# A change to a kernel

A Trainium2 kernel in raw Bass. Each change is traced through the code before it is run; then its result is given, and at the end why.

## The inputs

From the reference program:

~~~python
D_MODEL = 1024
BATCH = 1
SEQ = 512
DEPTH = 1
DEC_BATCH = 8
DEC_SEQ = 4
PAST_LEN = 4096
PAGE_SIZE = 128
W_POOL = D_MODEL // 2
POOL_WINDOWS = (2, 4, 8, 16)
N_POOL_GROUPS = len(POOL_WINDOWS)
POOL_GC = W_POOL // N_POOL_GROUPS
POOL_HIST = max(POOL_WINDOWS) - 1
W_SGU = D_MODEL // 2
SGU_HEADS = 4
SGU_HC = W_SGU // SGU_HEADS
CHUNK = 128
W_CONV = D_MODEL // 2
CONV_WIDTH = 31
CONV_HIST = CONV_WIDTH - 1
N_BRANCH = 3
IN_COLS = W_POOL + 2 * W_SGU + 2 * W_CONV + N_BRANCH * D_MODEL
N_GROUPS = 4
EXPERTS_PER_GROUP = 8
N_EXPERTS = N_GROUPS * EXPERTS_PER_GROUP
TOP_K_INNER = 2
D_EXPERT = D_MODEL // 2
MOE_BLOCK = 128
EPS = 1e-6
kernel_name = 'hybrid_pool_sgu_conv_hmoe_step'
_drawn_inputs = setup_inputs
def setup_inputs(seed: int = 0) -> dict:
    key = jax.random.key(seed)
    ks = jax.random.split(key, 32)
    f32 = jnp.float32
    def nrm(k, shape, scale):
        return jax.random.normal(k, shape, f32) * scale
    L = DEPTH
    return {
        'x_prompt': nrm(ks[0], (BATCH, SEQ, D_MODEL), 1.0),
        'x_sample': nrm(ks[1], (DEC_BATCH, DEC_SEQ, D_MODEL), 1.0),
        'state_pool': nrm(ks[2], (L, DEC_BATCH, POOL_HIST, W_POOL), 1.0),
        'state_conv': nrm(ks[3], (L, DEC_BATCH, CONV_HIST, W_CONV), 0.5),
        'mix_norm_g': 1.0 + nrm(ks[4], (L, D_MODEL), 0.05),
        'w_in': nrm(ks[5], (L, D_MODEL, IN_COLS), D_MODEL ** -0.5),
        'pool_w': nrm(ks[6], (L, N_POOL_GROUPS, POOL_GC, POOL_GC), POOL_GC ** -0.5),
        'pool_scale': 1.0 + nrm(ks[7], (L, W_POOL), 0.1),
        'sgu_norm_g': 1.0 + nrm(ks[8], (L, W_SGU), 0.05),
        'sgu_norm_b': nrm(ks[9], (L, W_SGU), 0.02),
        'sgu_w': nrm(ks[10], (L, SGU_HEADS, CHUNK, CHUNK), CHUNK ** -0.5),
        'sgu_b': 1.0 + nrm(ks[11], (L, SGU_HEADS, CHUNK), 0.1),
        'conv_w': nrm(ks[12], (L, CONV_WIDTH, W_CONV), CONV_WIDTH ** -0.5),
        'conv_b': nrm(ks[13], (L, W_CONV), 0.02),
        'conv_norm_g': 1.0 + nrm(ks[14], (L, W_CONV), 0.05),
        'conv_norm_b': nrm(ks[15], (L, W_CONV), 0.02),
        'w_branch_pool': nrm(ks[16], (L, W_POOL, D_MODEL), W_POOL ** -0.5),
        'w_branch_sgu': nrm(ks[17], (L, W_SGU, D_MODEL), W_SGU ** -0.5),
        'w_branch_conv': nrm(ks[18], (L, W_CONV, D_MODEL), W_CONV ** -0.5),
        'w_out': nrm(ks[19], (L, D_MODEL, D_MODEL), D_MODEL ** -0.5),
        'ffn_norm_g': 1.0 + nrm(ks[20], (L, D_MODEL), 0.05),
        'w_group': nrm(ks[21], (L, D_MODEL, N_GROUPS), D_MODEL ** -0.5),
        'b_group': nrm(ks[22], (L, N_GROUPS), 0.01),
        'w_router': nrm(ks[23], (L, D_MODEL, N_EXPERTS), D_MODEL ** -0.5),
        'b_router': nrm(ks[24], (L, N_EXPERTS), 0.01),
        'w_gate_e': nrm(ks[25], (L, N_EXPERTS, D_MODEL, D_EXPERT), D_MODEL ** -0.5),
        'w_up_e': nrm(ks[26], (L, N_EXPERTS, D_MODEL, D_EXPERT), D_MODEL ** -0.5),
        'w_down_e': nrm(ks[27], (L, N_EXPERTS, D_EXPERT, D_MODEL), D_EXPERT ** -0.5),
        'final_norm_g': 1.0 + nrm(ks[28], (D_MODEL,), 0.05),
    }
def setup_inputs(seed=0):
    import zlib
    import numpy as np
    out = dict(_drawn_inputs(seed))
    spreads = {}
    factors = {'b_router': 4.28}
    for name, (base, spread) in spreads.items():
        noise = np.random.default_rng([zlib.crc32(name.encode()), seed]).standard_normal(out[name].shape)
        drawn = base * np.exp(spread * noise) if base else spread * noise
        out[name] = __import__('jax').numpy.asarray(drawn.astype(out[name].dtype))
    for name, factor in factors.items():
        out[name] = (out[name] * factor).astype(out[name].dtype)
    return out
~~~

## The kernel

This version passes the check below. Parts that the changes do not touch are left out, as marked.

~~~python
from contextlib import ExitStack
import concourse.bass as bass
import concourse.mybir as mybir
import numpy as np
from concourse.alu_op_type import AluOpType as ALU
F32 = mybir.dt.float32
F32R = mybir.dt.float32r
I32 = mybir.dt.int32
ACT = mybir.ActivationFunctionType
AX = mybir.AxisListType.X
P = 128
D = 1024
KD = D // P
W = 512
KW = W // P
SEQ = 512
NSEQ, STEP = 8, 4
NS = NSEQ * STEP
T = SEQ + NS
HT = T // 2
NCH = SEQ // P + 1
PH, CH = 15, 30
TAPS = 31
WINDOWS = (2, 4, 8, 16)
NG, EPG, NE = 4, 8, 32
DE = 512
CAP = 64
MAXB = T // CAP
NOVF = (2 * T - 1) // CAP
NBLK = NE + NOVF
EPS = 1e-6
OFF = 8192.0
PEXT = PH + SEQ + NSEQ * (PH + STEP)
CEXT = CH + SEQ + NSEQ * (CH + STEP)
IN_COLS = W * 5 + 3 * D
def chunk_rows(c):
    return P if c < NCH - 1 else NS
def _columns(parts):
    at, out = 0, {}
    for name, n in parts:
        out[name] = slice(at, at + n)
        at += n
    return out, at
CONST, NCONST = _columns([
    ("ident", P), ("causal", P), ("before", P), ("ones", P), ("blocks", NS),
    ("expert", NE), ("group_of", NE), ("group", NG), ("place", P), ("block", NBLK), ("token2", NCH),
    ("valid", NCH), ("half", 1), ("steps", MAXB), ("further", NOVF), ("count", NG * 16), ("pad", 1),
])
def shape_constants():
# ... lines 50 to 60 left out
    c[:, CONST["place"]] = p % CAP
    c[:, CONST["block"]] = np.arange(NBLK)
    token = np.arange(NCH)[None, :] * P + p[:, None]
    c[:, CONST["token2"]] = 2 * token
# ... lines 65 to 71 left out
def build(nc, d, out):
    ctx = ExitStack()
    with ctx:
        program(nc, d, out, ctx)
def program(nc, d, out, ctx):
    def sb(name, shape, dt=F32):
        return ctx.enter_context(nc.sbuf_tensor(name, shape, dt))
    def next_place():
        return (nc.sbuf_base + 31) // 32 * 32
    def over(name, shape, dt, tensor_at, first=0):
        return nc.alloc_sbuf_tensor_at(name, shape, dt, offset=tensor_at + 4 * first)
    def sem(name):
        return ctx.enter_context(nc.semaphore(name))
    ctx.enter_context(nc.allow_non_contiguous_dma(reason="block-diagonal corner of the SGU weights"))
    gu0_at = next_place()
    gu0 = sb("gu0", [P, 2, KD, DE])
    ring = sb("ring", [P, 4 * D])
    slot1_at = next_place()
    slot1 = sb("slot1", [P, 12 * D])
    xx_at = next_place()
    xx = sb("xx", [P, 2 * KD * T])
    xh = sb("xh", [P, NCH * D])
    ybr_at = next_place()
    ybr = sb("ybr", [P, 3, KW, T])
    mid_at = next_place()
    mid = sb("mid", [P, 4736])
    cst = sb("cst", [P, NCONST])
    bias_rows = sb("bias_rows", [P, KW, P])
    pool_w = sb("pool_w", [P, KW, P])
    param = sb("param", [P, 160])
    row_a = sb("row_a", [P, T])
    router = sb("router", [P, KD, NG + NE])
    router_b = sb("router_b", [P, NG + NE])
    stat = sb("stat", [P, 112])
    gate_of = sb("gate_of", [P, 2, NCH])
    gidx = sb("gidx", [P, NBLK], I32)
    sidx = sb("sidx", [P, NBLK], I32)
    idx_now = sb("idx_now", [P, 4], I32)
    ovf = sb("ovf", [P, NOVF + 1], I32)
    ps = ctx.enter_context(nc.psum_tensor("ps", [P, 8, 512], F32))
    w_high = [over(f"w_high{s}", [P, KD, 256], F32R, gu0_at, s * 2 * D) for s in range(2)]
    w_low = [over(f"w_low{s}", [P, KD, 256], F32R, gu0_at, (2 + s) * 2 * D) for s in range(2)]
    x_high = over("x_high", [P, KD, T], F32R, xx_at)
    x_low = over("x_low", [P, KD, T], F32R, xx_at, KD * T)
    y_high = [over(f"y_high{b}", [P, KW, T], F32R, slot1_at, q * KW * T) for b, q in enumerate((2, 0, 1))]
    y_low = [over(f"y_low{b}", [P, KW, T], F32R, ybr_at, b * KW * T) for b in range(3)]
    m_high = over("m_high", [P, KD, T], F32R, slot1_at, 12 * D - KD * T)
    m_low = over("m_low", [P, KD, T], F32R, mid_at)
    wring = [ring[:, s * 2 * D:(s + 1) * 2 * D].rearrange("p (k n) -> p k n", k=KD) for s in range(2)]
    gu = [gu0[:], slot1[:, 0:8 * D].rearrange("p (m k f) -> p m k f", m=2, k=KD)]
    dn = [x.rearrange("p (k n) -> p k n", n=D) for x in (ring[:], slot1[:, 8 * D:12 * D])]
    proj = slot1[:, 0:16 * T].rearrange("p (q t) -> p q t", t=T)
    cext = slot1[:, 16 * T:16 * T + KW * CEXT].rearrange("p (q t) -> p q t", t=CEXT)
    step_w = slot1[0:NS, 16 * T + KW * CEXT:][:, 0:KW * NS].rearrange("p (h s) -> p h s", s=NS)
    states = slot1[:, KW * T:KW * T + 4 * W].rearrange("p (q t) -> p q t", t=W)
    x = xh[:].rearrange("p (c n) -> p c n", n=D)
    squares = proj[:, 3 * KW:4 * KW]
    gates = xh[:, 0:4 * T].rearrange("p (q t) -> p q t", t=T)
    tmp = [xh[:, 4 * T + i * PEXT:][:, 0:PEXT] for i in range(2)]
    pool_hist = xh[:, 4 * T + 2 * PEXT:][:, 0:KW * NSEQ * PH].rearrange("p (q t) -> p q t", t=NSEQ * PH)
    xT = xx[:, 0:KD * T].rearrange("p (k t) -> p k t", t=T)
    late_rows = xx[:, KD * T:]
    ffn_row, final_row = (late_rows[:, i * D:(i + 1) * D] for i in range(2))
    pool_d = mid[:, 0:KW * T].rearrange("p (q t) -> p q t", t=T)
    vn = mid[:, KW * T:KW * T + NCH * W].rearrange("p (c n) -> p c n", n=W)
    merged = mid[:, 0:KD * T].rearrange("p (q t) -> p q t", t=T)
    conv_rows = mid[:, 0:2 * W].rearrange("p (a n) -> p a n", n=W)
    pool_rows = mid[:, 2 * W:3 * W]
    sgu_w_rows = mid[:, 3 * W:4 * W].rearrange("p (h s) -> p h s", s=P)
    param_rows = mid[:, 4 * W:4 * W + 2 * P].rearrange("p (a n) -> p a n", n=P)
    junk = mid[:, 4 * W + 2 * P:4 * W + 2 * P + D]
    ya, yb, yc = (ybr[:, n] for n in range(3))
    sgu_rows = ybr[:, 1].rearrange("p q t -> p (q t)")[:, 0:2 * W].rearrange("p (a n) -> p a n", n=W)
    wsT = ybr[:, 1, KW - 1, 0:KW * P].rearrange("p (h t) -> p h t", t=P)
    flat_y = ybr[:].rearrange("p a q t -> p (a q t)")
    xn2 = flat_y[:, 0:NCH * D].rearrange("p (c n) -> p c n", n=D)
    at = [0]
    def scratch(*shape):
        n = int(np.prod(shape))
        v = mid[:, at[0]:at[0] + n]
        at[0] += n
        assert at[0] <= 4736
        if len(shape) == 2:
            v = v.rearrange("p (a b) -> p a b", b=shape[1])
        return v
    flat_x = xx[:, 0:KD * T]
    xg = [flat_x[:, s * 512:(s + 1) * 512] for s in range(2)]
    yo = [flat_x[:, 1024 + s * 512:][:, 0:512] for s in range(2)]
    hid = [flat_x[:, 2048 + s * 256:][:, 0:256] for s in range(2)]
    hT = [flat_x[:, 2560 + s * 256:][:, 0:256].rearrange("p (c m) -> p c m", c=2) for s in range(2)]
    sig = [flat_x[:, 3072 + s * 256:][:, 0:256] for s in range(2)]
    xgT = [flat_y[:, 5120 + s * 512:][:, 0:512].rearrange("p (c m) -> p c m", c=4) for s in range(2)]
    const = {k: cst[:, v] for k, v in CONST.items()}
    ident = const["ident"]
    MG, PSC, CB, CG, CNB, TAP = 0, 8, 12, 16, 20, 24
    xn2_dram = nc.dram_tensor("xn2_rows", (T, D), F32, kind="Internal").ap()
    y_dram = nc.dram_tensor("expert_rows", (T * 2 * 2, W), F32, kind="Internal").ap()
    def slot(r):
        return ps[:, 2 * r:2 * r + 2, 0:HT]
    def slot_flat(r, n=T):
        return ps[:, 2 * r:2 * r + 2, :].rearrange("p b n -> p (b n)")[:, 0:n]
    def halves(v):
        return v.rearrange("p (b n) -> p b n", b=2)
    def y_place(c):
        if c < 4:
            return gu0[:].rearrange("p m k f -> p (m k f)")[:, c * 2 * D:(c + 1) * 2 * D]
        return slot1[:, 0:2 * D]
    def halves_at(t, q):
        return t[:, bass.ds(q, 1)].rearrange("p a (b n) -> p (a b) n", b=2)
    logits = scratch(NCH, NG + NE)
    group_exp = scratch(NCH, NG)
    cand = scratch(NCH, NE)
    masked = scratch(NCH, NE)
    one_hot = [scratch(NCH, NE) for _ in range(2)]
    chosen_mask = scratch(NCH, NE)
    rank = scratch(NCH, NE)
    before_chunk = scratch(NCH + 1, NE)
    small = scratch(40, NCH)
    pair_exp = small[:, 0]
    at_place = [scratch(NCH, P) for _ in range(2)]
    in_block = [late_rows[:, 2 * D + i * NCH * 2 * NBLK:][:, 0:NCH * 2 * NBLK].rearrange("p (c n) -> p c n", c=NCH)
                for i in range(2)]
    junk_h = bias_rows[:].rearrange("p h t -> p (h t)")
    further = scratch(4, NE)
    compare = scratch(NE, MAXB)
    compare_e = scratch(NOVF, NE)
    at_further = scratch(1, NOVF)[:, 0]
    cand_b = scratch(NCH, NBLK)
    by_step = scratch(NCH, MAXB)
    x_loaded = sem("x_loaded")
# ... lines 202 to 204 left out
    late_loaded = sem("late_loaded")
    norm_rows_loaded = sem("norm_rows_loaded")
    high_ready = sem("high_ready")
    low_ready = sem("low_ready")
# ... lines 209 to 212 left out
    product = sem("product")
# ... lines 214 to 243 left out
    xn2_done = sem("xn2_done")
    xn2_stored = sem("xn2_stored")
    logits_in = sem("logits_in")
    exp_in = sem("exp_in")
    exp_done = sem("exp_done")
    chosen = sem("chosen")
    tables_in = sem("tables_in")
    routed = sem("routed")
    states_stored = sem("states_stored")
    outs_stored = sem("outs_stored")
    gu_loaded = [sem(f"gu_loaded{s}") for s in range(2)]
    dn_loaded = [sem(f"dn_loaded{s}") for s in range(2)]
    xg_loaded = [sem(f"xg_loaded{s}") for s in range(2)]
    waits_met = sem("waits_met")
    scattered = [sem(f"scattered{s}") for s in range(2)]
    xg_turned = sem("xg_turned")
    xgT_ready = sem("xgT_ready")
    gu_done = sem("gu_done")
    sig_ready = sem("sig_ready")
    hid_ready = sem("hid_ready")
    hid_turned = sem("hid_turned")
    hT_ready = sem("hT_ready")
    dn_done = sem("dn_done")
    yo_ready = sem("yo_ready")
    gather_idx = [sem(f"gather_idx{s}") for s in range(2)]
# ... lines 269 to 276 left out
    N_SETUP = 12
    A_SETUP, D_SETUP = KD + 2, KD + 2
    N_PROJ, A_PROJ = N_SETUP + 16, A_SETUP + 16
    N_V, A_V = N_PROJ + NCH, A_PROJ + NCH
    N_G0, A_G0 = N_V + 4, A_V + 4
    N_S, A_S, D_S = N_G0 + 11, A_G0 + 2 + KW, D_SETUP + 5 + KW
    NJ = D // (2 * P)
    N_D1, A_D1, D_D1 = N_S + 8 * (NJ - 1), A_S + 4 * (NJ - 1), D_S + 4 * (NJ - 1)
    N_D2, D_D2 = N_D1 + 6, D_D1 + 6
    N_B, A_B, D_B = N_D2 + 16, A_D1 + 8, D_D2 + 8
    N_O, D_O = N_B + 2 * NCH, D_B + 2 * NCH
    N_T, A_T, D_T = N_O + KD, A_B + KD // 2, D_O + KD // 2
    N_L, D_L = N_T + 1, D_T + 1
    w_in = d["w_in"][0]
    proj_cols = [3 * W, 3 * W + 256, 4 * W, 4 * W + 256, 0, 256, W, W + 256, 2 * W, 2 * W + 256]
    def gate_pair(b, j):
        return w_in[:, 5 * W + b * D + j * 256:][:, 0:256]
    def branch_pair(b, j):
        return d[("w_branch_pool", "w_branch_sgu", "w_branch_conv")[b]][0][:, j * 256:(j + 1) * 256]
# ... lines 296 to 304 left out
    FIRST_OUT = len(pairs) - 4
    LATE_TAPS = 3
    EARLY_TAPS = TAPS - LATE_TAPS * (NJ - 1)
    def expert_gu(m, e):
        w = d["w_gate_e" if m == 0 else "w_up_e"][0]
        return w[bass.ds(e, 1)].rearrange("e (h p c) f -> p (e h) (c f)", h=2, c=4)
    def expert_dn(e):
        return d["w_down_e"][0][bass.ds(e, 1)].rearrange("e (h p c) n -> p (e h) (c n)", h=2, c=2)
    @block.sync
    def _(sp):
# ... lines 315 to 318 left out
        for first, name in ((MG, "mix_norm_g"), (PSC, "pool_scale"), (CB, "conv_b"), (CG, "conv_norm_g"), (CNB, "conv_norm_b")):
            rows = d[name][0].rearrange("(k c) -> k c", c=P)
            sp.dma_start(param_rows[first:first + rows.shape[0], 1], rows).then_inc(param_loaded, 16)
        for n in range(2):
            sp.dma_start(wring[n], pairs[n].rearrange("(k p) n -> p k n", p=P)).then_inc(wring_loaded[n], 16)
# ... lines 324 to 332 left out
        late = [
            (pool_w[:], d["pool_w"][0].rearrange("g c n -> c g n")),
            (sgu_rows[:, 0], d["sgu_norm_g"][0].partition_broadcast(P)),
            (sgu_rows[:, 1], d["sgu_norm_b"][0].partition_broadcast(P)),
            (bias_rows[:], d["sgu_b"][0].partition_broadcast(P)),
            (router[:, :, 0:NG], d["w_group"][0].rearrange("(k p) n -> p k n", p=P)),
            (router[:, :, NG:], d["w_router"][0].rearrange("(k p) n -> p k n", p=P)),
            (router_b[:, 0:NG], d["b_group"][0].partition_broadcast(P)),
            (router_b[:, NG:], d["b_router"][0].partition_broadcast(P)),
        ]
        for dst, src in late:
# ... lines 344 to 346 left out
        for n in range(2, len(pairs)):
# ... lines 348 to 353 left out
                for b in range(NSEQ):
                    r = slice(b * STEP, (b + 1) * STEP)
                    sp.dma_start(out["pool_sample"][0][b, PH - STEP:PH], states[r, 1]).then_inc(states_stored, 16)
                    sp.dma_start(out["conv_sample"][0][b, CH - STEP:CH], states[r, 3]).then_inc(states_stored, 16)
            if n == FIRST_OUT + 2:
                sp.wait_ge(merged_done, KD)
                sp.dma_start(x[:, 0:4], d["x_prompt"][0].rearrange("(c p) n -> p c n", p=P)).then_inc(x_again, 16)
                sp.dma_start(x[0:NS, 4], d["x_sample"].rearrange("b i n -> (b i) n")).then_inc(x_again, 16)
                sp.dma_start(ffn_row, d["ffn_norm_g"][0].partition_broadcast(P)).then_inc(norm_rows_loaded, 16)
                sp.dma_start(final_row, d["final_norm_g"].partition_broadcast(P)).then_inc(norm_rows_loaded, 16)
            sp.wait_ge(low_ready, n - 1)
            rows = pairs[n].rearrange("(k p) n -> p k n", p=P)
            sp.dma_start(wring[n % 2][:, 0:rows.shape[1]], rows).then_inc(wring_loaded[n % 2], 16)
        def load_gate_up(e, s, m):
            sp.dma_start(gu[s][:, m].rearrange("p (h c) f -> p h (c f)", h=2), expert_gu(m, e)).then_inc(gu_loaded[s], 16)
        load_gate_up(1, 1, 0)
        sp.wait_ge(low_ready, len(pairs))
        sp.dma_start(dn[0].rearrange("p (h c) n -> p h (c n)", h=2), expert_dn(0)).then_inc(dn_loaded[0], 16)
        sp.wait_ge(product, N_O)
        load_gate_up(0, 0, 0)
        load_gate_up(0, 0, 1)
        for c in range(NCH):
            sp.wait_ge(xn2_done, c + 1)
            n = chunk_rows(c)
            sp.dma_start(xn2_dram[c * P:c * P + n], xn2[0:n, c]).then_inc(xn2_stored, 16)
        load_gate_up(1, 1, 1)
        sp.dma_start(dn[1].rearrange("p (h c) n -> p h (c n)", h=2), expert_dn(1)).then_inc(dn_loaded[1], 16)
        def load_expert(e, s, after):
            sp.wait_ge(gu_done, after)
            for m in range(2):
                sp.dma_start(gu[s][:, m].rearrange("p (h c) f -> p h (c f)", h=2), expert_gu(m, e)).then_inc(gu_loaded[s], 16)
            sp.wait_ge(dn_done, after)
            sp.dma_start(dn[s].rearrange("p (h c) n -> p h (c n)", h=2), expert_dn(e)).then_inc(dn_loaded[s], 16)
        with sp.Fori(1, NE // 2) as i:
            for s in range(2):
                load_expert(2 * i + s, s, 2 * i + s - 1)
        sp.wait_ge(routed, 1)
        n_over = sp.value_load(ovf[0:1, NOVF:NOVF + 1], min_val=0, max_val=NOVF)
        with sp.Fori(0, NOVF) as j:
            with sp.If(n_over > j):
                e = sp.value_load(ovf[0:1, bass.ds(j, 1)], min_val=0, max_val=NE - 1)
                load_expert(e, 0, NE + j)
        sp.wait_ge(gu_done, n_over + NE)
        sp.wait_ge(dn_done, n_over + NE)
        sp.wait_ge(scattered[0], n_over * 16 + 16 * (NE // 2))
        sp.wait_ge(scattered[1], 16 * (NE // 2))
# ... lines 400 to 403 left out
        for c in range(NCH):
            sp.wait_ge(final_done, c + 1)
            n = chunk_rows(c)
            dst = out["y_prompt"][0][c * P:(c + 1) * P] if c < NCH - 1 else out["y_sample"].rearrange("b i n -> (b i) n")
            sp.dma_start(dst, x[0:n, c]).then_inc(outs_stored, 16)
        sp.wait_ge(outs_stored, 16 * (1 + NCH))
        sp.wait_ge(states_stored, 16 * (4 + 2 * NSEQ))
    @block.tensor
    def _(pe):
# ... lines 413 to 443 left out
        def column_tiles(s, rhs, kt, r, c):
            high, low = rhs
            for k in range(kt):
                for w, parts in ((w_high[s], (high, low)), (w_low[s], (high,))):
                    for half in range(2):
                        for part in parts:
                            last = pe.matmul(ps[:, 2 * r + half, 0:HT], w[:, k, c * P:(c + 1) * P],
                                             part[:, k, half * HT:(half + 1) * HT],
                                             start=(k == 0 and len(parts) == 2 and part is high),
                                             stop=(k == kt - 1 and len(parts) == 1))
            return last
        xs = (x_high, x_low)
        pe.wait_ge(act_took, A_SETUP)
        pe.wait_ge(dve_took, D_SETUP)
        with pe.Fori(0, 4) as i:
            for s in range(2):
                pe.wait_ge(low_ready, i * 2 + (s + 1))
# ... lines 461 to 465 left out
        def token_chunks(lhs, w, s):
            for c in range(NCH):
                n = chunk_rows(c)
                for k in range(KD):
                    last = pe.matmul(ps[0:n, c, s * 256:(s + 1) * 256], lhs[:, k, c * P:c * P + n], w[:, k],
                                     start=(k == 0), stop=(k == KD - 1))
                if s == 1:
                    last.then_inc(product, 1)
            if s == 0:
                last.then_inc(half_rows, 1)
# ... lines 476 to 498 left out
        for n, (rows, prompt, sample) in enumerate([
            (PH, lambda q: proj[:, 8 + q, SEQ - PH:SEQ], lambda q: proj[:, 8 + q, SEQ:T]),
            (CH, lambda q: cext[:, q, SEQ:SEQ + CH], lambda q: proj[:, q, SEQ:T]),
        ]):
# ... lines 503 to 547 left out
        def channel_sum(r, src):
            for half in range(2):
                for q in range(KW):
                    last = pe.matmul(ps[:, 2 * r + half, 0:HT], const["ones"], src[:, q, half * HT:(half + 1) * HT],
                                     start=(q == 0), stop=(q == KW - 1))
            last.then_inc(product, 1)
# ... lines 554 to 567 left out
        channel_sum(1, squares)
        with pe.Fori(0, NJ // 2) as i:
            for g in range(4):
                if g % 2 == 0:
# ... lines 572 to 580 left out
        pe.wait_ge(merged_low, KD)
        with pe.Fori(0, 2) as i:
            for s in range(2):
                pe.wait_ge(low_ready, i * 2 + (FIRST_OUT + s + 1))
# ... lines 585 to 589 left out
        for k in range(KD):
            if k >= 4:
                pe.wait_ge(*((act_took, A_B + (k - 4) // 2 + 1) if k % 2 == 0 else (dve_took, D_O + (k - 4) // 2 + 1)))
            for c in range(NCH):
                n = chunk_rows(c)
# ... lines 595 to 609 left out
        pe.wait_ge(tables_in, 2)
        for n, (pl, bl) in enumerate((at_place[k], in_block[k]) for k in range(2)):
            for c in range(NCH):
                last = pe.matmul(ps[:, 4, 0:2 * NBLK], pl[:, c], bl[:, c], start=(n == 0 and c == 0),
                                 stop=(n == 1 and c == NCH - 1))
        last.then_inc(product, 1)
        def turn_rows(e, s, turn, free):
            pe.wait_ge(xg_loaded[s], turn * 16 + 16)
            if free is not None:
                pe.wait_ge(xgT_ready, free)
            v = xg[s].rearrange("p (m c) -> p m c", c=4)
            for c in range(4):
                last = pe.transpose(ps[:, s, c * P:(c + 1) * P], v[:, :, c], ident)
            last.then_inc(xg_turned, 1)
        def gate_up(e, s, turn, free):
            pe.wait_ge(xgT_ready, e + 1)
            pe.wait_ge(gu_loaded[s], turn * 32 + 32)
            if free is not None:
                pe.wait_ge(hid_ready, free)
            for k in range(KD):
                for g in range(2):
                    last = pe.matmul(ps[g * CAP:(g + 1) * CAP, 2 + s].rearrange("p (m f) -> p m f", m=2),
                                     xgT[s][:, k % 4, (k // 4) * CAP:(k // 4 + 1) * CAP],
                                     gu[s][:, :, k, g * 256:(g + 1) * 256], start=(k == 0), stop=(k == KD - 1))
            last.then_inc(gu_done, 1)
        def turn_hidden(e, s, turn, free):
            pe.wait_ge(hid_ready, e + 1)
            if free is not None:
                pe.wait_ge(hT_ready, free)
            v = hid[s].rearrange("p (m c) -> p m c", c=2)
            for c in range(2):
                last = pe.transpose(ps[:, 4 + s, c * P:(c + 1) * P], v[:, :, c], ident)
            last.then_inc(hid_turned, 1)
        def down(e, s, turn, free):
            pe.wait_ge(hT_ready, e + 1)
            pe.wait_ge(dn_loaded[s], turn * 16 + 16)
            if free is not None:
                pe.wait_ge(yo_ready, free)
            for k in range(4):
                for g in range(2):
                    last = pe.matmul(ps[g * CAP:(g + 1) * CAP, 6 + s], hT[s][:, k % 2, (k // 2) * CAP:(k // 2 + 1) * CAP],
                                     dn[s][:, k, g * W:(g + 1) * W], start=(k == 0), stop=(k == 3))
            last.then_inc(dn_done, 1)
        pe.wait_ge(routed, 1)
        turn_rows(0, 0, 0, None)
        for e in range(2):
            gate_up(e, e, 0, None)
            turn_rows(e + 1, 1 - e, e, None if e == 0 else 1)
            turn_hidden(e, e, 0, None)
            down(e, e, 0, None)
        with pe.Fori(1, NE // 2 - 1) as i:
            for s in range(2):
                e, free = 2 * i + s, 2 * i + s - 1
                gate_up(e, s, i, free)
                turn_rows(e + 1, 1 - s, i + s, free + 1)
                turn_hidden(e, s, i, free)
                down(e, s, i, free)
        i = NE // 2 - 1
        for s in range(2):
            e, free = 2 * i + s, 2 * i + s - 1
            gate_up(e, s, i, free)
            if s == 0:
                turn_rows(e + 1, 1, i, free + 1)
            turn_hidden(e, s, i, free)
            down(e, s, i, free)
        n_over = pe.value_load(ovf[0:1, NOVF:NOVF + 1], min_val=0, max_val=NOVF)
        with pe.Fori(0, NOVF) as j:
            with pe.If(n_over > j):
                for stage in (turn_rows, gate_up, turn_hidden, down):
                    stage(NE + j, 0, NE // 2 + j, NE + j)
    @block.scalar
    def _(act):
        n_own = [0]
        def own(instruction):
            n_own[0] += 1
            instruction.then_inc(act_step, 1)
            act.wait_ge(act_step, n_own[0])
        def high_part(s, turn, kt=KD):
            act.wait_ge(wring_loaded[s], turn * 16 + 16)
            nc.scalar.copy(w_high[s][:, 0:kt], wring[s][:, 0:kt]).then_inc(high_ready, 1)
        act.wait_ge(x_loaded, 32)
# ... lines 691 to 712 left out
        def take_projections(lo, hi):
            with act.Fori(lo, hi) as i:
                for r in range(4):
                    act.wait_ge(product, i * 4 + (N_SETUP + r + 1))
                    nc.scalar.copy(halves_at(proj, i * 4 + r), slot(r)).then_inc(act_took, 1)
                    if r % 2 == 1:
                        high_part(r // 2, i + 1)
# ... lines 720 to 731 left out
        def take_gate(g, r):
            return nc.scalar.activation(halves(gates[:, g]), slot(r), ACT.Sigmoid).then_inc(act_took, 1)
        for g in range(4):
# ... lines 735 to 738 left out
            if g == 0:
                act.wait_ge(root_in, 2)
                nc.scalar.activation(stat[:, 20:20 + NCH], stat[:, 15:15 + NCH], ACT.Sqrt).then_inc(root, 1)
        for n, rows in enumerate((PH, CH)):
            act.wait_ge(product, N_G0 + n + 1)
            bank = (6, 0)[n]
            nc.scalar.copy(states[0:rows, 2 * n], ps[0:rows, bank])
            nc.scalar.copy(states[0:NS, 2 * n + 1], ps[0:NS, bank + 1]).then_inc(act_took, 1)
        for g in range(KW):
# ... lines 748 to 763 left out
        for q in range(KW):
            act.wait_ge(*((centred, q + 1) if q < KW - 1 else (dve_took, D_D1 + 1)))
            nc.scalar.activation(squares[:, q], yc[:, q], ACT.Square).then_inc(squared, 1)
        for b in range(2):
# ... lines 768 to 813 left out
        nc.scalar.activation(pair_exp, pair_exp, ACT.Exp).then_inc(exp_done, 1)
        def silu(e, s, turn, free):
            act.wait_ge(gu_done, e + 1)
            if free is not None:
                act.wait_ge(hid_ready, free)
            nc.scalar.activation(sig[s], ps[:, 2 + s, 0:256], ACT.Silu).then_inc(sig_ready, 1)
        def take_hidden(e, s, turn, free):
            act.wait_ge(hid_turned, e + 1)
            if free is not None:
                act.wait_ge(dn_done, free)
            nc.scalar.copy(hT[s].rearrange("p c m -> p (c m)"), ps[:, 4 + s, 0:256]).then_inc(hT_ready, 1)
        def take_output(e, s, turn, free):
            act.wait_ge(dn_done, e + 1)
            if free is not None:
                act.wait_ge(scattered[s], turn * 16)
            nc.scalar.copy(yo[s], ps[:, 6 + s]).then_inc(yo_ready, 1)
        for e in range(2):
            for stage in (silu, take_hidden, take_output):
                stage(e, e, 0, None)
        with act.Fori(1, NE // 2) as i:
            for s in range(2):
                for stage in (silu, take_hidden, take_output):
                    stage(2 * i + s, s, i, 2 * i + s - 1)
        act.wait_ge(routed, 1)
        n_over = act.value_load(ovf[0:1, NOVF:NOVF + 1], min_val=0, max_val=NOVF)
        with act.Fori(0, NOVF) as j:
# ... lines 840 to 849 left out
    def _(dve):
        v = nc.vector
        n_own = [0]
        def own(instruction):
            n_own[0] += 1
            instruction.then_inc(dve_step, 1)
            dve.wait_ge(dve_step, n_own[0])
        def wide(a, shape):
            return a.broadcast_to(shape)
# ... lines 859 to 936 left out
        def merge(i, first_slot, taken):
            dve.wait_ge(act_took, i * 4 + A_S)
            for b in range(4):
                m = halves_at(merged, i * 2 + b % 2)
                t = halves(tmp[b % 2][:, 0:T])
                dve.wait_ge(product, i * 8 + (N_S + b + 1) if first_slot == 0 else N_D1 + 1 + b + 1)
                v.tensor_tensor(m if b < 2 else t, slot((first_slot + b) % 4), halves(gates[:, b]), ALU.mult).then_inc(dve_took, 1)
                if b >= 2:
                    dve.wait_ge(dve_took, i * 4 + (taken + b + 1))
                    v.tensor_tensor(m, m, t, ALU.add).then_inc(merged_part, 1)
            dve.wait_ge(merged_part, i * 2 + 2)
        dve.wait_ge(outs_stored, 16)
        with dve.Fori(0, NJ - 1) as i:
            merge(i, 0, D_S)
            for k in range(LATE_TAPS):
# ... lines 952 to 955 left out
        for q in range(KW):
            v.scalar_tensor_tensor(halves(yc[:, q]), slot(0), -1.0 / W, halves(yc[:, q]), ALU.mult, ALU.add).then_inc(
                centred if q < KW - 1 else dve_took, 1)
        merge(NJ - 1, 1, D_S + 1)
        dve.wait_ge(product, N_D2)
# ... lines 961 to 971 left out
        for q in range(KW):
            dve.wait_ge(conv_high, q + 1)
            v.tensor_tensor(y_low[2][:, q], yc[:, q], y_high[2][:, q].bitcast(F32), ALU.subtract).then_inc(conv_low, 1)
        with dve.Fori(0, NJ // 2) as i:
            for b in range(4):
                m = halves_at(merged, i * 4 + b)
# ... lines 978 to 991 left out
                dve.wait_ge(product, N_B + i * NCH + c + 1)
                v.tensor_tensor(x[0:n, c, i * W:(i + 1) * W], ps[0:n, c], x[0:n, c, i * W:(i + 1) * W],
                                ALU.add).then_inc(dve_took, 1)
        dve.wait_ge(mean_sq, 2)
        own(v.tensor_tensor(stat[:, 50:55], stat[:, 40:45], stat[:, 45:50], ALU.add))
        v.tensor_scalar(stat[:, 50:55], stat[:, 50:55], 1.0 / D, EPS, ALU.mult, ALU.add).then_inc(root_in, 1)
        dve.wait_ge(root, 4)
        own(v.reciprocal(stat[:, 60:65], stat[:, 55:60]))
        dve.wait_ge(dve_took, D_O)
        dve.wait_ge(norm_rows_loaded, 32)
        for c in range(NCH):
            n = chunk_rows(c)
            v.scalar_tensor_tensor(xn2[0:n, c], x[0:n, c], stat[0:n, 60 + c:61 + c], ffn_row[0:n],
                                   ALU.mult, ALU.mult).then_inc(xn2_done, 1)
        own(v.memset(logits, 0.0))
        for k in range(1, KD, 2):
            dve.wait_ge(product, N_O + k + 1)
            v.tensor_copy(xT[:, k], slot_flat(k % 4)).then_inc(dve_took, 1)
        dve.wait_ge(product, N_T + 1)
        lg = ps[:, 0, 0:NCH * (NG + NE)].rearrange("p (c e) -> p c e", c=NCH)
        own(v.tensor_tensor(logits[:, 0:4], lg[:, 0:4], wide(router_b[:].unsqueeze(1), [P, 4, NG + NE]), ALU.add))
        own(v.tensor_tensor(logits[0:NS, 4], lg[0:NS, 4], router_b[0:NS], ALU.add))
        def s5(i):
            return small[:, i]
        def w5(i, n):
            return wide(small[:, i].unsqueeze(2), [P, NCH, n])
        def c5(name, n):
            return wide(const[name].unsqueeze(1), [P, NCH, n])
# ... lines 1020 to 1061 left out
        for k in range(2):
# ... lines 1063 to 1080 left out
            own(v.tensor_tensor(in_block[k][:, :, 0:NBLK], cand_b, wide(const["token2"].unsqueeze(2), [P, NCH, NBLK]), ALU.mult))
            v.tensor_tensor(in_block[k][:, :, NBLK:], cand_b, w5(14, NBLK), ALU.mult).then_inc(tables_in, 1)
            dve.wait_ge(tables_in, k + 1)
        dve.wait_ge(product, N_L + 2)
        own(v.tensor_scalar(gidx[:], ps[:, 4, 0:NBLK], const["half"], None, ALU.add))
        v.tensor_scalar(sidx[:], ps[:, 4, NBLK:2 * NBLK], const["half"], OFF, ALU.add, ALU.add).then_inc(routed, 1)
        def take_rows(e, s, turn, free):
            dve.wait_ge(xg_turned, e + 1)
            if free is not None:
                dve.wait_ge(gu_done, free)
            v.tensor_copy(xgT[s].rearrange("p c m -> p (c m)"), ps[:, s]).then_inc(xgT_ready, 1)
        def times_up(e, s, turn, free):
            dve.wait_ge(sig_ready, e + 1)
            if free is not None:
                dve.wait_ge(hid_turned, free)
            v.tensor_tensor(hid[s], sig[s], ps[:, 2 + s, 256:512], ALU.mult).then_inc(hid_ready, 1)
        dve.wait_ge(xn2_stored, 16 * NCH)
        take_rows(0, 0, 0, None)
        for e in range(2):
# ... lines 1100 to 1121 left out
        for c in range(NCH):
            n = chunk_rows(c)
            dve.wait_ge(final_root, c + 1)
            own(v.reciprocal(stat[0:n, 70 + c:71 + c], stat[0:n, 65 + c:66 + c]))
            v.scalar_tensor_tensor(x[0:n, c], x[0:n, c], stat[0:n, 70 + c:71 + c], final_row[0:n], ALU.mult, ALU.mult).then_inc(final_done, 1)
    @block.gpsimd
    def _(pool):
        g = nc.gpsimd
        n_own = [0]
        def own(instruction):
            n_own[0] += 1
            instruction.then_inc(pool_step, 1)
            pool.wait_ge(pool_step, n_own[0])
# ... lines 1135 to 1137 left out
        def low_part(s, n, kt=KD):
            pool.wait_ge(high_ready, n + 1)
            g.tensor_tensor(w_low[s][:, 0:kt], wring[s][:, 0:kt], w_high[s][:, 0:kt].bitcast(F32), ALU.subtract).then_inc(low_ready, 1)
        def window_sums(q):
            pool.wait_ge(act_took, A_SETUP + 8 + q + 1)
            p_q = proj[:, 2 * KW + q]
            own(g.memset(tmp[0][:, 0:PH], 0.0))
            own(g.tensor_copy(tmp[0][:, PH:PH + SEQ], p_q[:, 0:SEQ]))
            ext = tmp[0][:, PH + SEQ:].rearrange("p (b i) -> p b i", i=PH + STEP)
            own(g.tensor_copy(ext[:, :, 0:PH], pool_hist[:, q].rearrange("p (b i) -> p b i", i=PH)))
            own(g.tensor_copy(ext[:, :, PH:], p_q[:, SEQ:T].rearrange("p (b i) -> p b i", i=STEP)))
            for level in range(q + 1):
                src, dst, shift = tmp[level % 2], tmp[(level + 1) % 2], 1 << level
                own(g.tensor_tensor(dst[:, shift:], src[:, shift:], src[:, 0:PEXT - shift], ALU.add))
                own(g.tensor_copy(dst[:, 0:shift], src[:, 0:shift]))
        def less_token(q):
            s = tmp[(q + 1) % 2]
            w = float(WINDOWS[q])
            own(g.tensor_scalar(pool_d[:, q, 0:SEQ], s[:, PH:PH + SEQ], 1 / w, None, ALU.mult))
            own(g.tensor_tensor(pool_d[:, q, 0:16], s[:, PH:PH + 16], const["count"][:, 16 * q:16 * q + 16], ALU.mult))
            own(g.tensor_scalar(pool_d[:, q, SEQ:T].rearrange("p (b i) -> p b i", i=STEP),
                                s[:, PH + SEQ:].rearrange("p (b i) -> p b i", i=PH + STEP)[:, :, PH:], 1 / w, None, ALU.mult))
            g.tensor_tensor(pool_d[:, q], pool_d[:, q], proj[:, 2 * KW + q], ALU.subtract).then_inc(pool_done, 1)
# ... lines 1161 to 1185 left out
        for s in range(2):
            low_part(s, FIRST_OUT + 2 + s)
        def gather(e, s, turn, free):
            if free is not None:
                pool.wait_ge(xg_turned, free)
                pool.sem_inc(waits_met, 1)
            g.tensor_copy(idx_now[:, s:s + 1], gidx[:, bass.ds(e, 1)]).then_inc(gather_idx[s], 1)
            pool.wait_ge(gather_idx[s], turn + 1)
            pool.sem_inc(waits_met, 1)
            pool.indirect_dma_start(xg[s], None, xn2_dram.rearrange("t (h n) -> (t h) n", h=2),
                                    bass.IndirectOffsetOnAxis(ap=idx_now[:, s:s + 1], axis=0)).then_inc(xg_loaded[s], 16)
        def scatter(e, s, turn, free):
            if free is not None:
                pool.wait_ge(scattered[s], turn * 16)
                pool.sem_inc(waits_met, 1)
            g.tensor_copy(idx_now[:, 2 + s:3 + s], sidx[:, bass.ds(e, 1)]).then_inc(scatter_idx[s], 1)
            pool.wait_ge(scatter_idx[s], turn + 1)
            pool.wait_ge(yo_ready, e + 1)
            pool.sem_inc(waits_met, 1)
            pool.indirect_dma_start(y_dram, bass.IndirectOffsetOnAxis(ap=idx_now[:, 2 + s:3 + s], axis=0), yo[s], None,
                                    bounds_check=4 * T - 1, oob_is_err=False).then_inc(scattered[s], 16)
        pool.wait_ge(routed, 1)
        pool.wait_ge(xn2_stored, 16 * NCH)
        gather(0, 0, 0, None)
        gather(1, 1, 0, None)
# ... lines 1211 to 1226 left out
INPUTS = [
# ... lines 1228 to 1232 left out
OUTPUTS = [
# ... lines 1234 to 1237 left out
def kernel(**inputs):
    import concourse.bacc as bacc
    from concourse.bass_utils import run_bass_kernel_spmd
    nc = bacc.Bacc("TRN2", target_bir_lowering=False, num_devices=1)
    arrays = {name: np.ascontiguousarray(inputs[name]) for name in INPUTS}
    arrays["shape_constants"] = shape_constants()
    d = {name: nc.dram_tensor("in_" + name, a.shape, F32, kind="ExternalInput").ap() for name, a in arrays.items()}
    out = {name: nc.dram_tensor("out_" + name, shape, F32, kind="ExternalOutput").ap() for name, shape in OUTPUTS}
    build(nc, d, out)
    result = run_bass_kernel_spmd(nc, [{"in_" + name: a for name, a in arrays.items()}], core_ids=[0]).results[0]
    return tuple(result["out_" + name] for name, _ in OUTPUTS)
~~~

## The check

Each version is built for the chip and then run in the instruction-level simulator with its race detector on. The run must end, and the outputs must be finite and agree with the reference within bounds. A version can fail by a data race, a semaphore race, a deadlock, NaN or inf, wrong values, a read of memory that it has not written, or a refusal by the build. The simulator fills memory that was never written with NaN and refuses most reads of bytes that still belong to an earlier tile.

## Change 1, to the kernel above

~~~diff
--- before.py
+++ after.py
@@ -92,9 +92,7 @@
     xx = sb("xx", [P, 2 * KD * T])
     xh = sb("xh", [P, NCH * D])
     ybr_at = next_place()
-    ybr = sb("ybr", [P, 3, KW, T])
-    mid_at = next_place()
-    mid = sb("mid", [P, 4736])
+    work = sb("work", [P, 3 * KW * T + 4736])
     cst = sb("cst", [P, NCONST])
     bias_rows = sb("bias_rows", [P, KW, P])
     pool_w = sb("pool_w", [P, KW, P])
@@ -109,6 +107,9 @@
     idx_now = sb("idx_now", [P, 4], I32)
     ovf = sb("ovf", [P, NOVF + 1], I32)
     ps = ctx.enter_context(nc.psum_tensor("ps", [P, 8, 512], F32))
+    ybr = work[:, 0:3 * KW * T].rearrange("p (a q t) -> p a q t", a=3, t=T)
+    mid = work[:, 3 * KW * T:]
+    mid_at = ybr_at + 4 * 3 * KW * T
     w_high = [over(f"w_high{s}", [P, KD, 256], F32R, gu0_at, s * 2 * D) for s in range(2)]
     w_low = [over(f"w_low{s}", [P, KD, 256], F32R, gu0_at, (2 + s) * 2 * D) for s in range(2)]
     x_high = over("x_high", [P, KD, T], F32R, xx_at)
@@ -118,8 +119,12 @@
     m_high = over("m_high", [P, KD, T], F32R, slot1_at, 12 * D - KD * T)
     m_low = over("m_low", [P, KD, T], F32R, mid_at)
     wring = [ring[:, s * 2 * D:(s + 1) * 2 * D].rearrange("p (k n) -> p k n", k=KD) for s in range(2)]
-    gu = [gu0[:], slot1[:, 0:8 * D].rearrange("p (m k f) -> p m k f", m=2, k=KD)]
-    dn = [x.rearrange("p (k n) -> p k n", n=D) for x in (ring[:], slot1[:, 8 * D:12 * D])]
+    late_rows = xx[:, KD * T:]
+    gu = [m.rearrange("p (m k f) -> p m k f", m=2, k=KD) for m in (gu0[:].rearrange("p m k f -> p (m k f)"), slot1[:, 0:8 * D])]
+    SPARE = (3 * KW * T + 4736) // 2
+    gu.append(work[:, 0:2 * SPARE].rearrange("p (m n) -> p m n", m=2)[:, :, 0:4 * D].rearrange("p m (k f) -> p m k f", k=KD))
+    dn = [m.rearrange("p (k n) -> p k n", n=D) for m in (ring[:], slot1[:, 8 * D:12 * D], late_rows[:, 0:4 * D])]
+    flat_y = work[:, 0:3 * KW * T]
     proj = slot1[:, 0:16 * T].rearrange("p (q t) -> p q t", t=T)
     cext = slot1[:, 16 * T:16 * T + KW * CEXT].rearrange("p (q t) -> p q t", t=CEXT)
     step_w = slot1[0:NS, 16 * T + KW * CEXT:][:, 0:KW * NS].rearrange("p (h s) -> p h s", s=NS)
@@ -130,8 +135,7 @@
     tmp = [xh[:, 4 * T + i * PEXT:][:, 0:PEXT] for i in range(2)]
     pool_hist = xh[:, 4 * T + 2 * PEXT:][:, 0:KW * NSEQ * PH].rearrange("p (q t) -> p q t", t=NSEQ * PH)
     xT = xx[:, 0:KD * T].rearrange("p (k t) -> p k t", t=T)
-    late_rows = xx[:, KD * T:]
-    ffn_row, final_row = (late_rows[:, i * D:(i + 1) * D] for i in range(2))
+    ffn_row = final_row = late_rows[:, 0:D]
     pool_d = mid[:, 0:KW * T].rearrange("p (q t) -> p q t", t=T)
     vn = mid[:, KW * T:KW * T + NCH * W].rearrange("p (c n) -> p c n", n=W)
     merged = mid[:, 0:KD * T].rearrange("p (q t) -> p q t", t=T)
@@ -143,7 +147,6 @@
     ya, yb, yc = (ybr[:, n] for n in range(3))
     sgu_rows = ybr[:, 1].rearrange("p q t -> p (q t)")[:, 0:2 * W].rearrange("p (a n) -> p a n", n=W)
     wsT = ybr[:, 1, KW - 1, 0:KW * P].rearrange("p (h t) -> p h t", t=P)
-    flat_y = ybr[:].rearrange("p a q t -> p (a q t)")
     xn2 = flat_y[:, 0:NCH * D].rearrange("p (c n) -> p c n", n=D)
     at = [0]
     def scratch(*shape):
@@ -160,7 +163,7 @@
     hid = [flat_x[:, 2048 + s * 256:][:, 0:256] for s in range(2)]
     hT = [flat_x[:, 2560 + s * 256:][:, 0:256].rearrange("p (c m) -> p c m", c=2) for s in range(2)]
     sig = [flat_x[:, 3072 + s * 256:][:, 0:256] for s in range(2)]
-    xgT = [flat_y[:, 5120 + s * 512:][:, 0:512].rearrange("p (c m) -> p c m", c=4) for s in range(2)]
+    xgT = [work[:, SPARE + 4 * D + s * 512:][:, 0:512].rearrange("p (c m) -> p c m", c=4) for s in range(2)]
     const = {k: cst[:, v] for k, v in CONST.items()}
     ident = const["ident"]
     MG, PSC, CB, CG, CNB, TAP = 0, 8, 12, 16, 20, 24
@@ -189,7 +192,7 @@
     small = scratch(40, NCH)
     pair_exp = small[:, 0]
     at_place = [scratch(NCH, P) for _ in range(2)]
-    in_block = [late_rows[:, 2 * D + i * NCH * 2 * NBLK:][:, 0:NCH * 2 * NBLK].rearrange("p (c n) -> p c n", c=NCH)
+    in_block = [xx[:, i * NCH * 2 * NBLK:][:, 0:NCH * 2 * NBLK].rearrange("p (c n) -> p c n", c=NCH)
                 for i in range(2)]
     junk_h = bias_rows[:].rearrange("p h t -> p (h t)")
     further = scratch(4, NE)
@@ -251,8 +254,8 @@
     routed = sem("routed")
     states_stored = sem("states_stored")
     outs_stored = sem("outs_stored")
-    gu_loaded = [sem(f"gu_loaded{s}") for s in range(2)]
-    dn_loaded = [sem(f"dn_loaded{s}") for s in range(2)]
+    gu_loaded = [sem(f"gu_loaded{s}") for s in range(3)]
+    dn_loaded = [sem(f"dn_loaded{s}") for s in range(3)]
     xg_loaded = [sem(f"xg_loaded{s}") for s in range(2)]
     waits_met = sem("waits_met")
     scattered = [sem(f"scattered{s}") for s in range(2)]
@@ -360,15 +363,17 @@
                 sp.dma_start(x[:, 0:4], d["x_prompt"][0].rearrange("(c p) n -> p c n", p=P)).then_inc(x_again, 16)
                 sp.dma_start(x[0:NS, 4], d["x_sample"].rearrange("b i n -> (b i) n")).then_inc(x_again, 16)
                 sp.dma_start(ffn_row, d["ffn_norm_g"][0].partition_broadcast(P)).then_inc(norm_rows_loaded, 16)
-                sp.dma_start(final_row, d["final_norm_g"].partition_broadcast(P)).then_inc(norm_rows_loaded, 16)
             sp.wait_ge(low_ready, n - 1)
             rows = pairs[n].rearrange("(k p) n -> p k n", p=P)
             sp.dma_start(wring[n % 2][:, 0:rows.shape[1]], rows).then_inc(wring_loaded[n % 2], 16)
         def load_gate_up(e, s, m):
-            sp.dma_start(gu[s][:, m].rearrange("p (h c) f -> p h (c f)", h=2), expert_gu(m, e)).then_inc(gu_loaded[s], 16)
+            rows = gu[s][:, m].rearrange("p (h c) f -> p h (c f)", h=2)
+            sp.dma_start(rows, expert_gu(m, e)).then_inc(gu_loaded[s], 16)
+        def load_down(e, s):
+            sp.dma_start(dn[s].rearrange("p (h c) n -> p h (c n)", h=2), expert_dn(e)).then_inc(dn_loaded[s], 16)
         load_gate_up(1, 1, 0)
         sp.wait_ge(low_ready, len(pairs))
-        sp.dma_start(dn[0].rearrange("p (h c) n -> p h (c n)", h=2), expert_dn(0)).then_inc(dn_loaded[0], 16)
+        load_down(0, 0)
         sp.wait_ge(product, N_O)
         load_gate_up(0, 0, 0)
         load_gate_up(0, 0, 1)
@@ -377,17 +382,26 @@
             n = chunk_rows(c)
             sp.dma_start(xn2_dram[c * P:c * P + n], xn2[0:n, c]).then_inc(xn2_stored, 16)
         load_gate_up(1, 1, 1)
-        sp.dma_start(dn[1].rearrange("p (h c) n -> p h (c n)", h=2), expert_dn(1)).then_inc(dn_loaded[1], 16)
+        load_down(1, 1)
+        load_down(2, 2)
+        sp.wait_ge(xn2_stored, 16 * NCH)
+        load_gate_up(2, 2, 0)
+        sp.wait_ge(routed, 1)
+        load_gate_up(2, 2, 1)
         def load_expert(e, s, after):
             sp.wait_ge(gu_done, after)
             for m in range(2):
-                sp.dma_start(gu[s][:, m].rearrange("p (h c) f -> p h (c f)", h=2), expert_gu(m, e)).then_inc(gu_loaded[s], 16)
+                load_gate_up(e, s, m)
             sp.wait_ge(dn_done, after)
-            sp.dma_start(dn[s].rearrange("p (h c) n -> p h (c n)", h=2), expert_dn(e)).then_inc(dn_loaded[s], 16)
-        with sp.Fori(1, NE // 2) as i:
+            load_down(e, s)
+        for s in range(2):
+            load_expert(3 + s, s, 1 + s)
+        sp.wait_ge(dn_done, 3)
+        sp.dma_start(final_row, d["final_norm_g"].partition_broadcast(P)).then_inc(norm_rows_loaded, 16)
+        with sp.Fori(0, NE // 2 - 3) as i:
             for s in range(2):
-                load_expert(2 * i + s, s, 2 * i + s - 1)
-        sp.wait_ge(routed, 1)
+                load_expert(2 * i + 5 + s, s, 2 * i + 4 + s)
+        load_expert(NE - 1, 0, NE - 2)
         n_over = sp.value_load(ovf[0:1, NOVF:NOVF + 1], min_val=0, max_val=NOVF)
         with sp.Fori(0, NOVF) as j:
             with sp.If(n_over > j):
@@ -621,16 +635,16 @@
             for c in range(4):
                 last = pe.transpose(ps[:, s, c * P:(c + 1) * P], v[:, :, c], ident)
             last.then_inc(xg_turned, 1)
-        def gate_up(e, s, turn, free):
+        def gate_up(e, s, w, loads, free):
             pe.wait_ge(xgT_ready, e + 1)
-            pe.wait_ge(gu_loaded[s], turn * 32 + 32)
+            pe.wait_ge(gu_loaded[w], loads * 32)
             if free is not None:
                 pe.wait_ge(hid_ready, free)
             for k in range(KD):
                 for g in range(2):
                     last = pe.matmul(ps[g * CAP:(g + 1) * CAP, 2 + s].rearrange("p (m f) -> p m f", m=2),
                                      xgT[s][:, k % 4, (k // 4) * CAP:(k // 4 + 1) * CAP],
-                                     gu[s][:, :, k, g * 256:(g + 1) * 256], start=(k == 0), stop=(k == KD - 1))
+                                     gu[w][:, :, k, g * 256:(g + 1) * 256], start=(k == 0), stop=(k == KD - 1))
             last.then_inc(gu_done, 1)
         def turn_hidden(e, s, turn, free):
             pe.wait_ge(hid_ready, e + 1)
@@ -640,43 +654,41 @@
             for c in range(2):
                 last = pe.transpose(ps[:, 4 + s, c * P:(c + 1) * P], v[:, :, c], ident)
             last.then_inc(hid_turned, 1)
-        def down(e, s, turn, free):
+        def down(e, s, w, loads, free):
             pe.wait_ge(hT_ready, e + 1)
-            pe.wait_ge(dn_loaded[s], turn * 16 + 16)
+            pe.wait_ge(dn_loaded[w], loads * 16)
             if free is not None:
                 pe.wait_ge(yo_ready, free)
             for k in range(4):
                 for g in range(2):
                     last = pe.matmul(ps[g * CAP:(g + 1) * CAP, 6 + s], hT[s][:, k % 2, (k // 2) * CAP:(k // 2 + 1) * CAP],
-                                     dn[s][:, k, g * W:(g + 1) * W], start=(k == 0), stop=(k == 3))
+                                     dn[w][:, k, g * W:(g + 1) * W], start=(k == 0), stop=(k == 3))
             last.then_inc(dn_done, 1)
         pe.wait_ge(routed, 1)
         turn_rows(0, 0, 0, None)
-        for e in range(2):
-            gate_up(e, e, 0, None)
-            turn_rows(e + 1, 1 - e, e, None if e == 0 else 1)
-            turn_hidden(e, e, 0, None)
-            down(e, e, 0, None)
-        with pe.Fori(1, NE // 2 - 1) as i:
-            for s in range(2):
-                e, free = 2 * i + s, 2 * i + s - 1
-                gate_up(e, s, i, free)
-                turn_rows(e + 1, 1 - s, i + s, free + 1)
-                turn_hidden(e, s, i, free)
-                down(e, s, i, free)
-        i = NE // 2 - 1
-        for s in range(2):
-            e, free = 2 * i + s, 2 * i + s - 1
-            gate_up(e, s, i, free)
-            if s == 0:
-                turn_rows(e + 1, 1, i, free + 1)
-            turn_hidden(e, s, i, free)
-            down(e, s, i, free)
+        for e in range(3):
+            gate_up(e, e % 2, e, 1, e - 1 if e > 1 else None)
+            turn_rows(e + 1, (e + 1) % 2, (e + 1) // 2, e if e else None)
+            turn_hidden(e, e % 2, e // 2, e - 1 if e > 1 else None)
+            down(e, e % 2, e, 1, e - 1 if e > 1 else None)
+        with pe.Fori(0, NE // 2 - 2) as i:
+            for w in range(2):
+                e = 2 * i + 3 + w
+                gate_up(e, 1 - w, w, i + 2, e - 1)
+                turn_rows(e + 1, w, i + 2, e)
+                turn_hidden(e, 1 - w, i + 1 + w, e - 1)
+                down(e, 1 - w, w, i + 2, e - 1)
+        e = NE - 1
+        gate_up(e, 1, 0, NE // 2, e - 1)
+        turn_hidden(e, 1, e // 2, e - 1)
+        down(e, 1, 0, NE // 2, e - 1)
         n_over = pe.value_load(ovf[0:1, NOVF:NOVF + 1], min_val=0, max_val=NOVF)
         with pe.Fori(0, NOVF) as j:
             with pe.If(n_over > j):
-                for stage in (turn_rows, gate_up, turn_hidden, down):
-                    stage(NE + j, 0, NE // 2 + j, NE + j)
+                turn_rows(NE + j, 0, NE // 2 + j, NE + j)
+                gate_up(NE + j, 0, 0, NE // 2 + 1 + j, NE + j)
+                turn_hidden(NE + j, 0, NE // 2 + j, NE + j)
+                down(NE + j, 0, 0, NE // 2 + 1 + j, NE + j)
     @block.scalar
     def _(act):
         n_own = [0]
@@ -998,7 +1010,7 @@
         dve.wait_ge(root, 4)
         own(v.reciprocal(stat[:, 60:65], stat[:, 55:60]))
         dve.wait_ge(dve_took, D_O)
-        dve.wait_ge(norm_rows_loaded, 32)
+        dve.wait_ge(norm_rows_loaded, 16)
         for c in range(NCH):
             n = chunk_rows(c)
             v.scalar_tensor_tensor(xn2[0:n, c], x[0:n, c], stat[0:n, 60 + c:61 + c], ffn_row[0:n],
~~~

### Trace

1. Hunks in order.
 - `ybr` and `mid` become views of one tensor `work` of 6528 + 4736 = 11264 columns.
 - `mid_at` becomes `ybr_at + 4*6528`.
 - A third weight slot appears: `gu[2]` in `work`, `dn[2]` in `late_rows[:, 0:4096]`.
 - `ffn_row = final_row = late_rows[:, 0:D]`.
 - `flat_y` is redefined over `work`; `xgT` moves to `work[SPARE+4096...]`.
 - `in_block` moves to the front of `xx`.
 - `gu_loaded` and `dn_loaded` get three semaphores each.
 - The early `final_row` DMA goes; one is issued after `sp.wait_ge(dn_done, 3)`.
 - SP loads expert 2 early, then shifts the expert loop.
 - PE `gate_up` and `down` take a weight slot and a load count, with the loops rewritten.
 - DVE waits `norm_rows_loaded` at 16 instead of 32.

2. Layout. `6528 * 4` = 26112 is a multiple of 32, so `mid_at` lands where it did, and `y_low` and `m_low` still alias the right columns. Column total is unchanged. SPARE = 5632. `gu[2]` m=0 takes `work` 0..4096 and m=1 takes 5632..9728; `xgT` takes 9728..10752, inside 11264. These ranges are disjoint.

3. Slots and counts. Experts 0, 1, 2 use slots 0, 1, 2, each at load 1. Expert 3 (i=0, w=0) waits `gu_loaded[0]` at 64, the second load of slot 0, which matches `load_expert(3, 0, 1)`. Middle, i=6, w=1: e = 16, slot 1, loads 8; slot 1 holds 1, 4, 6, ..., 16, so eight loads. Last: i=13 gives e = 29 and 30, loads 15; slot 1 holds fifteen loads. Expert 31 is slot 0's load 1 + 15 = 16 = `NE // 2`. Overflow blocks then use 17 + j. All agree.

4. Reuse of weights. `load_expert(5, 0, 4)` waits `gu_done` 4, and expert 3, the slot's last user, is then finished. i=12 loads 29 and 30 after 28 and 29; `load_expert(31, 0, 30)` waits for expert 29's increment. In every case the count covers the earlier reader.

5. Does the PE rotate its row and PSUM slots correctly? For e = 2i+3+w, s = 1-w equals e mod 2; `turn_rows(e+1, w, i+2, e)` has (e+1)//2 = i+2. `free` = e-1 for `hid_ready` means expert e-2 was consumed. No deadlock shows: `sp.wait_ge(dn_done, 3)` follows the loads of experts 3 and 4, and experts 0 to 2 need nothing later from SP.

6. `in_block` at its new place. 5 * 96 = 480 columns each, so `xx` 0..960, over `xT`. DVE writes it after `dve.wait_ge(product, N_T + 1)`, which follows the logits matmuls that read `xT`. Gathers later overwrite these columns through `xg`, but `pool.wait_ge(routed, 1)` follows `product` N_L + 2, raised by the matmuls that read `in_block`. Closed by that chain.

7. `dn[2]` over `ffn_row`. `load_down(2, 2)` stands after SP's loop of `sp.wait_ge(xn2_done, c + 1)` up to 5, and the DVE reads of `ffn_row` carry those increments. Ordered.

8. `gu[2]` m=0 over `xn2`. `xn2` is `flat_y[:, 0:5120]`; the load overwrites columns 0..4096, chunks 0 to 3. SP waits only `xn2_stored` at 80, which shows the stores have read the rows. Who else reads `xn2`? The PE loop over `k in range(KD)` and the chunks, whose results `v.tensor_copy(xT[:, k], slot_flat(k % 4))` copies plainly. Its matmul operand is in the omitted lines 595 to 609. The logits get only `router_b` added afterwards, with no per-token factor, so normalised rows are evidently what is turned. SP's last `product` wait is N_O, before those turns, which raise it up to N_T. Nothing printed on SP between `xn2_stored` and this load waits for N_T. A race here is strongly indicated, though its reading line is not printed.

9. `gu[2]` m=1 covers `mid` up to offset 3200 and is gated by `routed`. The at_place matmuls are complete by then. DVE's `sidx` write raises `routed` after its tables; scratch users in omitted lines cannot be checked.

10. `final_row`. Its new DMA raises `norm_rows_loaded` from 16 to 32. Its WAR side holds: `dn_done` 3 means expert 2's down product has finished with `dn[2]`. Who waits for 32? Before the change, DVE did so at the `xn2` step: `dve.wait_ge(norm_rows_loaded, 32)`. That line now reads 16, satisfied by `ffn_row` alone. No hunk adds a second wait anywhere, on DVE or on SP.

11. Could another wait order it? The final loop reads `final_row[0:n]` after `dve.wait_ge(final_root, c + 1)` and its own reciprocal. `final_root` goes back to the expert outputs. Those need later DMA loads that SP issued after the `final_row` DMA. The Trainium skill's page on DMA says completion is not FIFO per issuing engine and that only a DMA's own full semaphore count shows its data has landed. So later `gu_loaded` or `dn_loaded` increments do not stand in. In time the row has long landed, with 27 experts between, so values would likely be right; the ordering is still missing. The omitted DVE lines 1100 to 1121 are unchanged, and had no reason to wait again when 32 was met early.

12. Weighing. The `final_row` read has no wait for its DMA on any schedule, which an ordering-based detector reports regardless of timing. The `xn2` overwrite is met earlier in the run, and may also spoil routing if the DMA wins, but its reader is in unseen lines. Both are unordered accesses to SBUF. Slot arithmetic, counts and layout hold. The forecast is a failure by a data race, first at `load_gate_up(2, 2, 0)` against the turning of `xn2`, else at `final_row`.

Verdict before the run: it fails with a data race (chance of passing: 5 in 100).

### Result

The version failed with a data race.

~~~text
RaceCondition: Single-core race (core 0)
WRITE(work) without proper synchronization with prior op READ(work) which is PE instruction #3335, but this WRITE is only synchronized with PE instructions through #3334. The current op is SDMA packets on HWDGE queue of SP (qSPDynamicHW) engines 0,1,2,3,4,5,6,7,8,9,10,11,12,13,14,15 (#127 on engine 0).
Prior Instruction I-2212 :  PE Matmult wait:S[xn2_done]>=5 out=[dt.float32@ps_set:[[4096, 128], [1, 128]]] in=[dt.float32@cst_set:[[888, 128], [1, 128]], dt.float32@work_set:[[11264, 128], [1, 128]]] start_tensor_calc=True stop_tensor_calc=True is_transpose=True tile_size=(128, 128) tile_position=(0, 0) 
Current Instruction I-241 :  SP DMACopy wait:S[xn2_stored]>=80 out=[dt.float32@work_set:[[11264, 128], [2048, 2], [1, 2048]]] in=[dt.float32@in_w_gate_e_set+1048576:[[2048, 128], [262144, 2], [1, 2048]]] queue=qSPDynamicHW mode=Copy oob_is_err=True cce_op=AluOpType.bypass single_packet=False ant_dge_precooked=True  update:S[gu_loaded2]+=16
~~~

## Trying a fix

Step 8 found it: I-241, gated by `xn2_stored` at 80, overwrites `work` under PE transpose #3335 (I-2212); SP covers PE only through #3334. SP must wait for `product` at N_T before that load. Step 10's missing wait for `final_row` is mended too.

~~~diff
--- before.py
+++ after.py
@@ -386,4 +386,5 @@
         load_down(2, 2)
         sp.wait_ge(xn2_stored, 16 * NCH)
+        sp.wait_ge(product, N_T)
         load_gate_up(2, 2, 0)
         sp.wait_ge(routed, 1)
@@ -1132,4 +1133,5 @@
             own(v.scalar_tensor_tensor(x[0:n, c], yr[:, 0], gate_of[0:n, 0, c:c + 1], x[0:n, c], ALU.mult, ALU.add))
             v.scalar_tensor_tensor(x[0:n, c], yr[:, 1], gate_of[0:n, 1, c:c + 1], x[0:n, c], ALU.mult, ALU.add).then_inc(summed, 1)
+        dve.wait_ge(norm_rows_loaded, 32)
         for c in range(NCH):
             n = chunk_rows(c)
~~~

`N_T = N_O + KD`, and DVE's `N_O + k + 1` waits show one increment per turned `k`, so the load follows every transpose. The turning needs nothing later from SP, so no deadlock. DVE's second wait covers `final_row`, whose DMA is issued long before. The slot counts agree. The remaining risk is a left-out user of `work` or `late_rows` under the third slot, which the first race would have hidden. Chance of passing: 82 in 100.

The patched version passed the check.

The run confirms that SP's wait for `product` at N_T cures the race; the patched version was not run on a chip. The load can no longer overlap the turning of `xn2`, while the third weight slot stays. DVE's wait for `norm_rows_loaded` at 32 was not tested alone. "Step 10's missing wait for `final_row`" is no second fault: full counts of later loads on the same engines, which PE awaits, already order that row.

## Why change 1 failed

The deciding rule comes from the code and the message: an overwrite must be ordered after every reader, and stores and transposes signal separately. Before the change nothing was laid over `xn2` that early; `xgT` begins at column 5120.

A chip would be harmed on schedules where the weights land first, since the Trainium skill's architecture page says engines synchronise only through semaphores; how often was not measured.

The trace in hindsight. Step 8 decided it, naming the load, `xn2` and the missing wait for N_T; it inferred the reader from left-out lines, and the message confirms it. Step 9 rested partly on unseen lines.

Step 11 is false: "only a DMA's own full semaphore count shows its data has landed". The Trainium skill's page on DMA says each engine's increment lands after all that engine's earlier writes. A later 128-partition weight load uses all 16 engines, like the broadcast `final_row` load, so its full count covers that row.

Step 12 is false: "The `final_row` read has no wait for its DMA on any schedule, which an ordering-based detector reports". PE waits for the full counts of weight loads issued after that DMA, and the results pass through ACT and DVE before the final read. The patched version adds a direct wait there, so its pass alone does not settle this point; the order of the writes does.

To carry over. When a prefetch is laid over a buffer that both a DMA store and another engine read, check that its write is ordered after each reader. Before calling an earlier DMA unordered, check whether a later DMA of the same queue that uses all of its engines was awaited in full.
